# A change to a kernel

A Trainium2 kernel in Tile. Each change is traced through the code before it is run; then its result is given, and at the end why.

## The inputs

From the reference program:

~~~python
D_MODEL = 1024
BATCH = 1
SEQ = 256
DEPTH = 2
BRANCH_WIDTH = D_MODEL // 2
N_BRANCHES = 3
A_HEAD_DIM = 64
A_HEADS = BRANCH_WIDTH // A_HEAD_DIM
IDX_HEADS = 4
IDX_DIM = 64
INDEX_TOPK = 256
B_HEAD_DIM = 64
B_HEADS = BRANCH_WIDTH // B_HEAD_DIM
C_HEAD_DIM = 128
C_HEADS = BRANCH_WIDTH // C_HEAD_DIM
CONV_WIDTH = 4
DELTA_CHUNK = 64
Q_BLOCK = 128
ROPE_THETA = 500000.0
ROT_DIM = A_HEAD_DIM // 4
FFN_DIM = 2 * D_MODEL
NORM_EPS = 1e-6
L2_EPS = 1e-6
IN_SIZES = (
    A_HEADS * A_HEAD_DIM,
    A_HEAD_DIM,
    A_HEAD_DIM,
    IDX_HEADS * IDX_DIM,
    IDX_DIM,
    IDX_HEADS,
    3 * BRANCH_WIDTH,
    B_HEADS,
    3 * BRANCH_WIDTH,
    BRANCH_WIDTH,
    C_HEADS,
    C_HEADS,
    N_BRANCHES * D_MODEL,
)
IN_DIM = 7636
kernel_name = 'hybrid_dsa_fox_gdn_macaron'
_drawn_inputs = setup_inputs
def setup_inputs(seed: int = 0) -> dict:
    key = jax.random.key(seed)
    ks = jax.random.split(key, 24)
    f32 = jnp.float32
    def nrm(k, shape, scale):
        return jax.random.normal(k, shape, f32) * scale
    def gain(k, shape):
        return 1.0 + 0.02 * jax.random.normal(k, shape, f32)
    dt = jnp.exp(jax.random.uniform(ks[10], (DEPTH, C_HEADS), f32, np.log(0.001), np.log(0.1)))
    return {
        'x': nrm(ks[0], (BATCH, SEQ, D_MODEL), 1.0),
        'ffn1_norm': gain(ks[1], (DEPTH, D_MODEL)),
        'ffn1_w_in': nrm(ks[2], (DEPTH, D_MODEL, 2 * FFN_DIM), D_MODEL ** -0.5),
        'ffn1_w_out': nrm(ks[3], (DEPTH, FFN_DIM, D_MODEL), FFN_DIM ** -0.5),
        'mix_norm': gain(ks[4], (DEPTH, D_MODEL)),
        'w_in': nrm(ks[5], (DEPTH, D_MODEL, IN_DIM), D_MODEL ** -0.5),
        'b_gate': nrm(ks[6], (DEPTH, N_BRANCHES * D_MODEL), 0.1),
        'b_forget': 3.0 + nrm(ks[7], (DEPTH, B_HEADS), 0.5),
        'conv_w': nrm(ks[8], (DEPTH, CONV_WIDTH, 3 * BRANCH_WIDTH), CONV_WIDTH ** -0.5),
        'a_log': jnp.log(jax.random.uniform(ks[9], (DEPTH, C_HEADS), f32, 1.0, 16.0)),
        'dt_bias': dt + jnp.log(-jnp.expm1(-dt)),
        'delta_norm': gain(ks[11], (DEPTH, C_HEAD_DIM)),
        'w_branch_a': nrm(ks[12], (DEPTH, BRANCH_WIDTH, D_MODEL), BRANCH_WIDTH ** -0.5),
        'w_branch_b': nrm(ks[13], (DEPTH, BRANCH_WIDTH, D_MODEL), BRANCH_WIDTH ** -0.5),
        'w_branch_c': nrm(ks[14], (DEPTH, BRANCH_WIDTH, D_MODEL), BRANCH_WIDTH ** -0.5),
        'w_out': nrm(ks[15], (DEPTH, D_MODEL, D_MODEL), D_MODEL ** -0.5),
        'ffn2_norm': gain(ks[16], (DEPTH, D_MODEL)),
        'ffn2_w_in': nrm(ks[17], (DEPTH, D_MODEL, 2 * FFN_DIM), D_MODEL ** -0.5),
        'ffn2_w_out': nrm(ks[18], (DEPTH, FFN_DIM, D_MODEL), FFN_DIM ** -0.5),
        'final_norm': gain(ks[19], (D_MODEL,)),
    }
def setup_inputs(seed=0):
    import zlib
    import numpy as np
    out = dict(_drawn_inputs(seed))
    spreads = {}
    factors = {'ffn1_norm': 2.71, 'delta_norm': 5.07, 'ffn2_norm': 4.522, 'final_norm': 2.841}
    for name, (base, spread) in spreads.items():
        noise = np.random.default_rng([zlib.crc32(name.encode()), seed]).standard_normal(out[name].shape)
        drawn = base * np.exp(spread * noise) if base else spread * noise
        out[name] = jnp.asarray(drawn.astype(out[name].dtype))
    for name, factor in factors.items():
        out[name] = (out[name] * factor).astype(out[name].dtype)
    return out
~~~

## The kernel

This version passes the check below. Parts that the changes do not touch are left out, as marked.

~~~python
from contextlib import ExitStack
import numpy as np
import concourse.bass as bass
import concourse.tile as tile
from concourse import mybir
from concourse._compat import with_exitstack
F32 = mybir.dt.float32
F32R = mybir.dt.float32r
AF = mybir.ActivationFunctionType
OP = mybir.AluOpType
AX = mybir.AxisListType
P = 128
D = 1024
T = 256
KD = D // P
DEPTH = 2
FFN = 2 * D
BW = D // 2
CD = 128
EPS = 1e-6
L2_EPS = 1e-6
NEG = -1e30
GONE = -3e38
TOPK = T // 4
UK = 2
UN = 512
SCOLS = 468
S_IQ, S_IK, S_AK, S_AV, S_IW, S_BF, S_CB, S_CA = 0, 256, 320, 384, 448, 452, 460, 464
LEVELS = (16,)
C_ID, C_TRI, C_MASK, C_MASKT, C_LVL = 0, 128, 384, 640, 768
C_ROPE = C_LVL + 128 * len(LEVELS)
C_SEL = C_ROPE + 32
C_D16 = C_SEL + 10
C_O16 = C_D16 + 128
C_E16 = C_O16 + 128
N_CONST = C_E16 + 16
P_NORM, P_CONV = 0, 24
N_PAR = 72
R_DN, R_ALOG, R_DT, R_BF = 0, 128, 132, 136
N_ROW = 144
LOG1P = [1.0 / (2 * i + 1) for i in range(9)]
CP = 0.6
CADD = 1
SEQ = (("g", 0), ("g", 1), ("b", 0), ("g", 2), ("b", 1), ("b", 2))
PACE = 0.6
OFF = 1000
EOFF = 1000
GD = 3.0
LIM = 3.0
class Engine:
    def __init__(self, emit, engine, fixed, per):
        self.emit, self.engine, self.fixed, self.per, self.t = emit, engine, fixed, per, 0.0
    def __getattr__(self, name):
        f = getattr(self.engine, name)
        def call(*args, **kw):
            aps = [a for a in (*args, *kw.values()) if hasattr(a, "shape")]
            n = max(int(np.prod(a.shape[1:])) for a in aps)
# ... lines 58 to 68 left out
class Emit:
# ... lines 70 to 77 left out
        self.V = Engine(self, nc.vector, 0.07, 0.00104)
        self.S = Engine(self, nc.scalar, 0.1, 0.00083)
        self.G = Engine(self, nc.gpsimd, 0.1, 0.0022)
        self.tasks = []
        self.raw, self.parts = {}, {}
        self.dma_i = self.split_i = self.used = 0
    def issue_dma(self):
        i = self.dma_i
        if i < len(self.units):
            ap, n = self.units[i]
            r = self.raw_pool.tile([P, UK, UN], F32, name=f"raw{i}", tag="raw")
            self.nc.sync.dma_start(r[:, :, :n], ap)
            self.raw[i] = r
            self.dma_i += 1
    def split(self):
# ... lines 93 to 97 left out
        hi = self.hl_pool.tile([P, UK, UN], F32R, name=f"hi{i}", tag="hi")
        lo = self.hl_pool.tile([P, UK, UN], F32R, name=f"lo{i}", tag="lo")
        with self.tc.high_priority(offset=OFF):
            self.S.activation(hi[:, :, :n], r[:, :, :n], AF.Copy)
            self.V.tensor_tensor(lo[:, :, :n], r[:, :, :n], hi.bitcast(F32)[:, :, :n], op=OP.subtract)
        self.parts[i] = (hi, lo)
        self.split_i += 1
        self.issue_dma()
    def next_unit(self):
        while self.split_i < min(self.used + self.n_hl, len(self.units)):
            self.split()
        self.used += 1
        return self.parts.pop(self.used - 1)
    def mm(self, out, lhsT, rhs, start=True, stop=True, cost=0.218):
        self.nc.tensor.matmul(out, lhsT, rhs, start=start, stop=stop, skip_group_check=True)
        self.t += cost
    def tr(self, out, in_, ident):
        self.nc.tensor.transpose(out, in_, ident)
        self.t += 0.11
    def add(self, gen, rank=0, pace=PACE):
        task = [self.t, gen, self.t, rank, pace]
        self.tasks.append(task)
        self.tasks.sort(key=lambda a: a[3])
        return task
    def run(self, gen):
        task = self.add(gen)
        self.step(task)
        return task
    def step(self, task):
        self.fin, self.chain, self.last = self.t, self.t, None
        try:
            d = next(task[1]) or 0.0
            task[2] = max(task[2], self.fin + 0.25) + d
            task[0] = self.t + task[4] * max(task[2] - self.t, 0.0)
        except StopIteration:
            self.tasks = [a for a in self.tasks if a is not task]
    def live(self, task):
        return any(a is task for a in self.tasks)
    def tick(self):
        for task in list(self.tasks):
            if max(self.V.t, self.S.t) > self.t + self.limit:
                return
            if task[0] <= self.t and self.live(task):
                self.step(task)
    def finish(self, task):
        while self.live(task):
            self.step(task)
    def finish_all(self):
        while self.tasks:
            self.step(min(self.tasks, key=lambda a: a[0]))
@with_exitstack
def trunk_kernel(ctx: ExitStack, tc: tile.TileContext, x, consts, par, rows, bgate, fnorm,
# ... lines 150 to 153 left out
    cp = ctx.enter_context(tc.tile_pool(name="cp", bufs=1))
    rawp = ctx.enter_context(tc.tile_pool(name="rawp", bufs=4))
    hlp = ctx.enter_context(tc.tile_pool(name="hlp", bufs=3))
    wk = ctx.enter_context(tc.tile_pool(name="wk", bufs=2))
    dp = ctx.enter_context(tc.tile_pool(name="dp", bufs=2, space=bass.MemoryType.DRAM))
    ps = ctx.enter_context(tc.tile_pool(name="ps", bufs=4, space=bass.MemoryType.PSUM))
    pa = ctx.enter_context(tc.tile_pool(name="pa", bufs=2, space=bass.MemoryType.PSUM))
    pc = ctx.enter_context(tc.tile_pool(name="pc", bufs=2, space=bass.MemoryType.PSUM))
# ... lines 162 to 178 left out
    E = Emit(tc, rawp, hlp, units, 4, 3)
    V, S, G = E.V, E.S, E.G
    xs = cp.tile([P, 2, D], F32, name="xs")
    for tb in range(2):
        nc.sync.dma_start(xs[:, tb, :], x[tb])
    cst = cp.tile([P, N_CONST], F32, name="cst")
    nc.scalar.dma_start(cst, consts)
    prm = cp.tile([P, DEPTH, N_PAR], F32, name="prm")
    nc.scalar.dma_start(prm, par)
    for _ in range(4):
        E.issue_dma()
    row = cp.tile([P, DEPTH, N_ROW], F32, name="row")
    nc.scalar.dma_start(row, bass.AP(tensor=rows.tensor, offset=rows.offset,
                                     ap=[[0, P], [N_ROW, DEPTH], [1, N_ROW]]))
    ident = cst[:, C_ID:C_ID + P]
    tri1 = cst[:, C_TRI:C_TRI + 2 * P]
    ones = cst[:, C_TRI + P:C_TRI + 2 * P]
    mask = cst[:, C_MASK:C_MASK + 2 * P]
    maskT = cst[:, C_MASKT:C_MASKT + P]
    mhalf = cp.tile([P, 8], F32, name="mhalf")
    V.memset(mhalf, -0.5)
    phalf = cp.tile([P, 8], F32, name="phalf")
    V.memset(phalf, 0.5)
    has_m = any(p == "m" for p, _ in phases)
    if has_m:
        ohr = cp.tile([P, 8], F32R, name="ohr")
        V.tensor_copy(ohr, cst[:, C_SEL + 2:C_SEL + 10])
    def k4(name, dt=F32):
        return wk.tile([P, 1024], dt, name=name, tag="k4", bufs=21)
    def ktiles(name, n):
        return [v3(k4(name, F32R), 4) for _ in range(n)]
    def kt(s, k, n=1):
        return s[k // 4][:, k % 4, :] if n == 1 else s[k // 4][:, k % 4:k % 4 + n, :]
    def kt32(s, k, n=1):
        a = s[k // 4].bitcast(F32)
        return a[:, k % 4, :] if n == 1 else a[:, k % 4:k % 4 + n, :]
    def v3(t, a):
        return t.rearrange("p (a b) -> p a b", a=a)
    def sumsq(ssq, n):
        for tb in range(2):
            sq = wk.tile([P, 512], F32, name="sq", tag="k2", bufs=6)
            S.activation(sq, xs[:, tb, n * 512:(n + 1) * 512], AF.Square,
                                 accum_out=ssq[:, tb, n:n + 1])
    def rms(ssq):
        r = wk.tile([P, 2], F32, name="rstd", tag="rstd", bufs=2)
        V.tensor_tensor(r, ssq[:, :, 0], ssq[:, :, 1], op=OP.add)
        V.tensor_scalar(r, r, 1.0 / D, EPS, op0=OP.mult, op1=OP.add)
        G.tensor_tensor(out=r, in0=r, in1=mhalf[:, :2], op=OP.pow)
        return r
    def x_half(nrm, n, xh, xl, ssq):
        sumsq(ssq, n)
        yield
        for j in range(2):
            pt = (pa if j else pc).tile([P, 2, T], F32, name="xt", tag="s")
# ... lines 233 to 236 left out
            for i in range(2):
# ... lines 238 to 240 left out
                V.scalar_tensor_tensor(kt(xl, k), pt[:, i, :], gain, kt32(xh, k),
                                               op0=OP.mult, op1=OP.subtract)
    def new_xt():
        xh, xl = ktiles("xh", 2), ktiles("xl", 2)
        ssq = wk.tile([P, 2, 2], F32, name="ssq", tag="ssq", bufs=2)
        return xh, xl, ssq
    def form_a(pt, sh, sl, ks, wh, wl, n, first, last):
        for tb in range(2):
            t0 = tb * P
            for i in range(UK):
                k = ks + i
                a, b = first and i == 0, last and i == UK - 1
                E.mm(pt[tb][:, :n], kt(sh, k)[:, t0:t0 + P], wh[:, i, :n], a, False, 0.216)
                E.mm(pt[tb][:, :n], kt(sh, k)[:, t0:t0 + P], wl[:, i, :n], False, False, 0.216)
                E.mm(pt[tb][:, :n], kt(sl, k)[:, t0:t0 + P], wh[:, i, :n], False, b, 0.216)
                E.tick()
    def form_b(pt, sh, sl, ks, wh, wl, first, last):
        for m in range(4):
            o = pt[m // 2][:, (m % 2) * T:(m % 2 + 1) * T]
            m0 = m * P
            for i in range(UK):
                k = ks + i
                a, b = first and i == 0 and m % 2 == 0, last and i == UK - 1
                E.mm(o, wh[:, i, m0:m0 + P], kt(sh, k), a, False, 0.109)
                E.mm(o, wh[:, i, m0:m0 + P], kt(sl, k), False, False, 0.109)
                E.mm(o, wl[:, i, m0:m0 + P], kt(sh, k), False, b, 0.109)
            E.tick()
    def banks(name):
        return [ps.tile([P, 512], F32, name=name, tag="mm") for _ in range(2)]
    def gemm(sh, sl, form, n=UN, need=()):
        pt = banks("pt")
        for u in range(KD // UK):
            wh, wl = E.next_unit()
            for uu, task in need:
                if uu == u:
                    E.finish(task)
            if form == "a":
                form_a(pt, sh, sl, u * UK, wh, wl, n, u == 0, u == KD // UK - 1)
            else:
                form_b(pt, sh, sl, u * UK, wh, wl, u == 0, u == KD // UK - 1)
        return pt
    def ffn_act(pt, c, rs, hh, hl):
        h = []
        for tb in range(2):
            th = wk.tile([P, T], F32, name="th", tag="k1", bufs=5)
            S.activation(th, pt[tb][:, :T], AF.Tanh, scale=rs[:, 2 + tb:3 + tb])
            a = wk.tile([P, T], F32, name="ha", tag="k1", bufs=5)
            V.scalar_tensor_tensor(a, th, 1.0, pt[tb][:, :T], op0=OP.add, op1=OP.mult)
            b = wk.tile([P, T], F32, name="hb", tag="k1", bufs=5)
# ... lines 290 to 292 left out
        tp = (pa if c % 2 else pc).tile([P, 2, T], F32, name="hT", tag="s")
# ... lines 294 to 296 left out
        S.activation(kt(hh, 2 * c, 2), tp, AF.Copy)
        V.tensor_tensor(kt(hl, 2 * c, 2), tp, kt32(hh, 2 * c, 2), op=OP.subtract)
    def norm_gain(i, l):
        return prm[:, l, P_NORM + 8 * i:P_NORM + 8 * (i + 1)]
    def next_norm(pi):
        if pi + 1 < len(phases):
            p, l = phases[pi + 1]
            return norm_gain({"f1": 0, "m": 1, "f2": 2}[p], l)
        return None
    def ffn(pi, st):
# ... lines 307 to 311 left out
        for c in range(8):
            need = [(0, tasks[0]), (2, tasks[1])] if c == 0 else ()
            pt = gemm(xh, xl, "a", need=need)
            if c == 0:
                r = rms(ssq)
                rs = wk.tile([P, 6], F32, name="rs", tag="rs")
# ... lines 318 to 325 left out
                wh, wl = E.next_unit()
                E.finish(htask[u])
                form_a(pt, hh, hl, u * UK, wh, wl, UN, u == 0, u == 7)
            for tb in range(2):
                xn = xs[:, tb, n * 512:(n + 1) * 512]
                V.scalar_tensor_tensor(xn, pt[tb], 0.5, xn, op0=OP.mult, op1=OP.add)
            if nxt is not None:
                ntasks.append(E.run(x_half(nxt, n, new[0], new[1], new[2])))
            else:
                sumsq(new[2], n)
        return (*new, ntasks)
    def k2(name):
        return wk.tile([P, 512], F32, name=name, tag="k2", bufs=6)
    def tiny(name, n, bufs=2):
        return wk.tile([P, n], F32, name=name, tag="t_" + name, bufs=bufs)
    def rows_bc(r, name):
        pt = pa.tile([P, 512], F32, name="bc", tag="s")
        for tb in range(2):
            E.tr(pt[:, tb * P:(tb + 1) * P], r[:, tb:tb + 1].to_broadcast([P, P]), ident)
        o = wk.tile([P, T], F32, name=name, tag=name, bufs=1)
        S.activation(o, pt[:, :T], AF.Copy)
        return o
    def conv_evac(pt, xpad, rbc):
        for j in range(2):
            V.tensor_tensor(xpad[:, 2 * j:2 * j + 2, 3:], v3(pt[j], 2),
                                    rbc[:, None, :].to_broadcast([P, 2, T]), op=OP.mult)
    def conv(xpad, cw, blk, fm):
        f = v3(fm, 4)
        for m in range(4):
            w = lambda i: cw[:, 4 * (blk + m) + i:4 * (blk + m) + i + 1]
            S.activation(f[:, m, :], xpad[:, m, 0:T], AF.Copy, scale=w(0))
            for i in range(1, 4):
# ... lines 358 to 360 left out
        for j in range(2):
            s = slice(j * 512, (j + 1) * 512)
            th = k2("cth")
            S.activation(th, fm[:, s], AF.Tanh)
            V.scalar_tensor_tensor(fm[:, s], th, 1.0, fm[:, s], op0=OP.add, op1=OP.mult)
            yield
    def gates_small(l, sm, gd):
        rw = row[:, l]
        bc = lambda a, b: rw[:, None, a:b].to_broadcast([P, 2, b - a])
        z = tiny("z", 24)
        zv = v3(z, 2)
        V.tensor_tensor(zv[:, :, :8], sm[:, :, S_BF:S_BF + 8], bc(R_BF, R_BF + 8), op=OP.add)
        V.tensor_tensor(zv[:, :, 8:], sm[:, :, S_CA:S_CA + 4], bc(R_DT, R_DT + 4), op=OP.add)
        V.tensor_scalar(zv[:, :, :8], zv[:, :, :8], -1.0, None, op0=OP.mult)
        e = tiny("e", 24)
        V.scalar_tensor_tensor(e, z, -1.0, z, op0=OP.mult, op1=OP.max)
        S.activation(e, e, AF.Exp, scale=-1.0)
        bt = gd["beta"] = tiny("beta", 8)
        S.activation(v3(bt, 2), sm[:, :, S_CB:S_CB + 4], AF.Tanh, scale=0.5)
        ea = tiny("ea", 4)
        S.activation(ea, rw[:, R_ALOG:R_ALOG + 4], AF.Exp)
        V.tensor_scalar(bt, bt, 1.0, 0.5, op0=OP.add, op1=OP.mult)
        s = tiny("s", 24)
        V.tensor_scalar(s, e, 2.0, None, op0=OP.add)
        V.reciprocal(s, s)
        V.tensor_tensor(s, s, e, op=OP.mult)
        s2 = tiny("s2", 24)
        V.tensor_tensor(s2, s, s, op=OP.mult)
        p = tiny("p", 24)
        V.tensor_scalar(p, s2, LOG1P[-1], None, op0=OP.mult)
        for c in LOG1P[-2:0:-1]:
            V.scalar_tensor_tensor(p, p, c, s2, op0=OP.add, op1=OP.mult)
        V.scalar_tensor_tensor(p, p, 1.0, s, op0=OP.add, op1=OP.mult)
        V.tensor_scalar(z, z, 0.0, None, op0=OP.max)
        V.scalar_tensor_tensor(p, p, 2.0, z, op0=OP.mult, op1=OP.add)
        pv = v3(p, 2)
        lf = gd["lf"] = tiny("lf", 256, 1)
        V.tensor_scalar(lf.rearrange("p (t a h) -> p t a h", t=2, a=16),
                                pv[:, :, None, :8].to_broadcast([P, 2, 16, 8]), -1.0, None, op0=OP.mult)
        g = tiny("g", 8)
        V.scalar_tensor_tensor(v3(g, 2), pv[:, :, 8:], -1.0, ea[:, None, :].to_broadcast([P, 2, 4]),
                                       op0=OP.mult, op1=OP.mult)
        yield GD
        pt = pc.tile([P, 512], F32, name="gc", tag="s")
        E.mm(pt[:, 0:8], tri1[:, :P], g, True, True)
        E.mm(pt[:, 8:12], ones, g[:, 0:4], False, True)
        gc, ngc = gd["gc"], gd["ngc"] = tiny("gc", 12), tiny("ngc", 8)
        V.tensor_copy(gc, pt[:, 0:12])
        V.tensor_scalar(ngc, gc[:, :8], -1.0, None, op0=OP.mult)
        eg = gd["eg"] = tiny("eg", 12)
        S.activation(eg, gc, AF.Exp)
        kd = gd["kdec"] = tiny("kdec", 4)
        V.tensor_tensor(kd, gc[:, 8:12], gc[:, 0:4], op=OP.subtract)
        S.activation(kd, kd, AF.Exp)
    def branch_c(l, qkv, gd, hh, hl, need):
# ... lines 416 to 418 left out
        q4, kk4, vv4 = v3(fq, 4), v3(fk, 4), v3(fv, 4)
        ssk = tiny("ssk", 8)
        eT = []
        for t in range(2):
            pt = pc.tile([P, 512], F32, name="gr", tag="s")
            for h in range(4):
                E.tr(pt[:, h * P:(h + 1) * P], gd["gc"][:, 4 * t + h:4 * t + h + 1].to_broadcast([P, P]), ident)
            e = k2("eT")
            V.tensor_tensor(v3(e, 4), v3(pt, 4), maskT[:, None, :].to_broadcast([P, 4, P]), op=OP.add)
            for h in range(4):
                c = 4 * t + h
# ... lines 430 to 432 left out
            yield
        nT, wT = k4("nT"), k4("wT")
        sc = tiny("sc", 8)
        junk = tiny("junk", P)
        for t in range(2):
            for hp in range(2):
                pt = pc.tile([P, 2, 2, P], F32, name="gq", tag="s")
# ... lines 440 to 447 left out
                                                   accum_out=ssk[:, c:c + 1])
                c = 4 * t + 2 * hp
                s = sc[:, c:c + 2]
                V.tensor_scalar(ssk[:, c:c + 2], ssk[:, c:c + 2], L2_EPS, None, op0=OP.add)
                V.reciprocal(s, ssk[:, c:c + 2])
                V.tensor_tensor(s, s, gd["beta"][:, c:c + 2], op=OP.mult)
                for i in range(2):
                    ee = eT[t][:, (2 * hp + i) * P:(2 * hp + i + 1) * P]
                    for j, dst in ((0, nT), (1, wT)):
                        V.scalar_tensor_tensor(dst[:, (c + i) * P:(c + i + 1) * P], pt[:, i, j, :],
                                                       sc[:, c + i:c + i + 1], ee, op0=OP.mult, op1=OP.mult)
                yield
        rk = tiny("rk", 8)
        G.tensor_tensor(out=rk, in0=ssk, in1=phalf, op=OP.pow)
        kdf = tiny("kdf", 4)
        V.tensor_tensor(kdf, gd["kdec"], sc[:, :4], op=OP.mult)
        aq = tiny("aq", 8)
        for t in range(2):
            pt = pc.tile([P, 512], F32, name="qt", tag="s")
            for h in range(4):
                E.tr(pt[:, h * P:(h + 1) * P], q4[:, h, t * P:(t + 1) * P], ident)
            for h in range(4):
                c = 4 * t + h
                S.activation(junk, pt[:, h * P:(h + 1) * P], AF.Square, accum_out=aq[:, c:c + 1])
            yield
        V.tensor_scalar(aq, aq, L2_EPS, CD * EPS, op0=OP.add, op1=OP.mult)
        rv, kd = k4("rv"), k2("kd")
        for t in range(2):
            pt = pc.tile([P, 512], F32, name="vt", tag="s")
            for h in range(4):
                E.tr(pt[:, h * P:(h + 1) * P], vv4[:, h, t * P:(t + 1) * P], ident)
            for h in range(4):
                c = 4 * t + h
                S.activation(rv[:, c * P:(c + 1) * P], pt[:, h * P:(h + 1) * P], AF.Copy,
                                     scale=rk[:, c:c + 1])
            yield
        pt = pc.tile([P, 512], F32, name="kt", tag="s")
        for h in range(4):
            E.tr(pt[:, h * P:(h + 1) * P], kk4[:, h, 0:P], ident)
        for h in range(4):
            S.activation(kd[:, h * P:(h + 1) * P], pt[:, h * P:(h + 1) * P], AF.Copy, scale=kdf[:, h:h + 1])
        yield
        Z, X, T1 = k4("Z"), k4("X"), k4("T1")
        half = lambda a, t: a[:, t * 512:(t + 1) * 512]
        nd, nb, zc = k4("nd"), [k4("nb") for _ in range(2)], tiny("zc", P, 1)
        for t in range(2):
            V.tensor_tensor(v3(half(nd, t), 4), v3(half(nT, t), 4),
                            cst[:, None, C_O16:C_O16 + P].to_broadcast([P, 4, P]), op=OP.mult)
        cp16 = tiny("cp16", P, 1)
        V.tensor_reduce(v3(cp16, 8), nd.rearrange("p (q k r) -> p q r k", q=8, k=8), axis=AX.X, op=OP.add)
        G.tensor_copy(v3(zc, 8), cst[:, None, C_E16:C_E16 + 16].to_broadcast([P, 8, 16]))
        dr = dp.tile([P, P], F32, name="dr", tag="dr")
        nc.sync.dma_start(dr, cp16)
        for i in range(2):
            nc.sync.dma_start(nb[i], bass.AP(tensor=dr.tensor, offset=dr.offset + i * 1024,
                                               ap=[[2048, 8], [0, 16], [1, 1024]]))
        yield 4.0
        zv = v3(zc, 8)
        tmp = tiny("ztmp", P, 1)
        for m in range(15):
            k = 15 - m
            G.tensor_tensor(out=v3(tmp, 8)[:, :, :k], in0=nb[m // 8].rearrange("p (m q r) -> p m q r", m=8, q=8)[:, m % 8, :, m + 1:],
                            in1=zv[:, :, m:m + 1].to_broadcast([P, 8, k]), op=OP.mult)
            G.tensor_tensor(out=zv[:, :, m + 1:], in0=zv[:, :, m + 1:], in1=v3(tmp, 8)[:, :, :k], op=OP.subtract)
            if m % 4 == 3:
                yield
        for t in range(2):
            V.tensor_tensor(half(Z, t).rearrange("p (q k r) -> p q k r", q=4, k=8),
                            zv[:, 4 * t:4 * t + 4, None, :].to_broadcast([P, 4, 8, 16]),
                            cst[:, None, C_D16:C_D16 + P].rearrange("p o (k r) -> p o k r", k=8).to_broadcast([P, 4, 8, 16]),
                            op=OP.mult)
            V.transpose(half(X, t), half(Z, t))
        for t in range(2):
            pt = pc.tile([P, 512], F32, name="t1", tag="s")
            for h in range(4):
                c = 4 * t + h
                E.mm(pt[:, h * P:(h + 1) * P], nT[:, c * P:(c + 1) * P], X[:, c * P:(c + 1) * P])
            V.tensor_tensor(v3(half(T1, t), 4), v3(pt, 4),
                            cst[:, None, C_LVL:C_LVL + P].to_broadcast([P, 4, P]), op=OP.mult)
            yield
        for t in range(2):
            pt = pc.tile([P, 512], F32, name="dz", tag="s")
            for h in range(4):
                c = 4 * t + h
                E.mm(pt[:, h * P:(h + 1) * P], T1[:, c * P:(c + 1) * P], Z[:, c * P:(c + 1) * P])
            V.tensor_tensor(half(Z, t), half(Z, t), pt, op=OP.subtract)
            V.transpose(half(X, t), half(Z, t))
            yield
        nv, xv, zv8, tv = v3(nT, 8), v3(X, 8), v3(Z, 8), v3(T1, 8)
        for b in (32, 64):
            tops = range(0, P, 2 * b)
            for src in range(2):
                for r0 in tops:
                    top, bot = slice(r0, r0 + b), slice(r0 + b, r0 + 2 * b)
                    pt = pc.tile([P, 512], F32, name="lv", tag="s")
# ... lines 543 to 553 left out
            if b == 32:
                pt = pc.tile([P, 512], F32, name="xz", tag="s")
# ... lines 556 to 559 left out
                yield
        vh, o = T1, X
        St = k2("St")
        def solve(t):
            pt = pc.tile([P, 512], F32, name="vh", tag="s")
            for h in range(4):
                c = 4 * t + h
                E.mm(pt[:, h * P:(h + 1) * P], Z[:, c * P:(c + 1) * P], rv[:, c * P:(c + 1) * P])
            S.activation(half(vh, t), pt, AF.Copy)
        def wv(t):
            pt = pc.tile([P, 512], F32, name="wv", tag="s")
            for h in range(4):
                c = 4 * t + h
                E.mm(pt[:, h * P:(h + 1) * P], wT[:, c * P:(c + 1) * P], vh[:, c * P:(c + 1) * P])
            return pt
        solve(0)
        yield
        pt = pc.tile([P, 512], F32, name="st", tag="s")
# ... lines 578 to 580 left out
        pt = wv(0)
        V.tensor_copy(half(o, 0), pt)
        yield
        pt = pc.tile([P, 512], F32, name="ks", tag="s")
        for h in range(4):
            E.mm(pt[:, h * P:(h + 1) * P], kk4[:, h, P:T], St[:, h * P:(h + 1) * P])
        eks = k2("eks")
        for h in range(4):
            S.activation(eks[:, h * P:(h + 1) * P], pt[:, h * P:(h + 1) * P], AF.Copy,
                                 scale=gd["eg"][:, 4 + h:5 + h])
        V.tensor_tensor(half(rv, 1), half(rv, 1), eks, op=OP.subtract)
        pt = pc.tile([P, 512], F32, name="qs", tag="s")
        for h in range(4):
# ... lines 594 to 600 left out
        pt = wv(1)
        V.tensor_tensor(half(o, 1), half(o, 1), pt, op=OP.add)
        so = tiny("so", 8)
        for c in range(8):
            S.activation(junk, o[:, c * P:(c + 1) * P], AF.Square, accum_out=so[:, c:c + 1])
        V.scalar_tensor_tensor(so, so, 1.0 / CD, aq, op0=OP.mult, op1=OP.add)
        G.tensor_tensor(out=so, in0=so, in1=mhalf, op=OP.pow)
# ... lines 608 to 612 left out
        for j in range(2):
            pt = pc.tile([P, 2, T], F32, name="yc", tag="s")
# ... lines 615 to 620 left out
            S.activation(kt(hh, 8 + 2 * j, 2), pt, AF.Copy)
            V.tensor_tensor(kt(hl, 8 + 2 * j, 2), pt, kt32(hh, 8 + 2 * j, 2), op=OP.subtract)
    def rope(t, n0, nh):
        for tb in range(2):
            v = t[:, tb, n0:n0 + 64 * nh].rearrange("p (h d) -> p h d", d=64)
            x1, x2 = v[:, :, 0:8], v[:, :, 8:16]
            c = cst[:, None, C_ROPE + 8 * tb:C_ROPE + 8 * tb + 8].to_broadcast([P, nh, 8])
            s = cst[:, None, C_ROPE + 16 + 8 * tb:C_ROPE + 24 + 8 * tb].to_broadcast([P, nh, 8])
            r = [tiny(f"rp{i}", 64).rearrange("p (h d) -> p h d", d=8)[:, :nh, :] for i in range(4)]
            for o, a, b in ((r[0], x1, c), (r[1], x2, s), (r[2], x2, c), (r[3], x1, s)):
                G.tensor_tensor(out=o, in0=a, in1=b, op=OP.mult)
            G.tensor_tensor(out=x1, in0=r[0], in1=r[1], op=OP.subtract)
            G.tensor_tensor(out=x2, in0=r[2], in1=r[3], op=OP.add)
    def softmax_pv(br, bias, score, pv, hh, hl):
# ... lines 635 to 637 left out
        def logits(j):
            b, p0, npair = jobs[j]
            n = P * (b + 1)
            L = k4("L")
            lv = L.rearrange("p (h s) -> p h s", s=n)
            nh = 2 * npair
            mx, rs = tiny("mx", 8, 3), tiny("rsum", 8, 3)
            pts = [pa.tile([P, npair, n], F32, name="lg", tag="s") for _ in range(2)]
            for i in range(npair):
                for g in range(2):
                    score(pts[g][:, i, :], rows[g], p0 + i, g, b, i == 0)
            for g in range(2):
                V.tensor_tensor(lv[:, g * npair:(g + 1) * npair, :], pts[g],
                                bias(b)[:, None, :].to_broadcast([P, npair, n]), op=OP.add)
            V.tensor_reduce(mx[:, :nh], lv, axis=AX.X, op=OP.max, negate=True)
            for h in range(nh):
# ... lines 654 to 659 left out
        def transposes(j):
            b, p0, npair = jobs[j]
            lv = pr.pop(j)
            ptt[j] = []
            for kb in range(b + 1):
                for h0 in range(0, 2 * npair, 4):
                    pt = pa.tile([P, 512], F32, name="pT", tag="s")
                    for h in range(4):
                        E.tr(pt[:, h * P:(h + 1) * P], lv[:, h0 + h, kb * P:(kb + 1) * P], ident)
                    o = k2("PT")
                    S.activation(o, pt, AF.Copy)
                    ptt[j].append(o)
        def values(j):
            b, p0, npair = jobs[j]
            pts = ptt.pop(j)
            pt = pa.tile([P, npair, P], F32, name="pv", tag="s")
# ... lines 676 to 697 left out
    def branch_a(sm, aq, hh, hl):
# ... lines 699 to 709 left out
        for tb in range(2):
            pt = pa.tile([P, 4, P], F32, name="ti", tag="s")
# ... lines 712 to 719 left out
        for b in range(2):
            n = P * (b + 1)
            r = k4("rel")
            for g in range(2):
                pt = pa.tile([P, 2, T], F32, name="ix", tag="s")
# ... lines 725 to 728 left out
            sc = wk.tile([P, T], F32, name="score", tag="k1", bufs=5)
# ... lines 730 to 743 left out
            bb = wk.tile([P, T], F32, name="selb", tag=f"selb{b}", bufs=1)
# ... lines 745 to 747 left out
            if b == 0:
                for tb in range(2):
                    pt = pa.tile([P, 4, P], F32, name="tq", tag="s")
# ... lines 751 to 753 left out
        def score(o, rr, p, g, b, first):
            E.mm(o, qv[rr, p, b * P:(b + 1) * P], iv[rr, 3, :P * (b + 1)], first, True, cost=0.217 * (b + 1))
        def pv(pt, rows, pe, po, p0, npair, kb, first, last):
            for rr, m in zip(rows, (pe, po)):
                E.mm(pt[rr].rearrange("p a b -> p (a b)"), sm[:, kb, S_AV:S_AV + 64], m, first, last,
                     cost=0.12 * npair)
        yield from softmax_pv(0, lambda b: bias[b][:, :P * (b + 1)], score, pv, hh, hl)
    def branch_b(gd, bq, bk, bv, hh, hl, after):
        E.finish(after)
        pt = pa.tile([P, 512], F32, name="cc", tag="s")
# ... lines 764 to 766 left out
        cr = wk.tile([P, T], F32R, name="cr", tag="cr", bufs=1)
        cq = wk.tile([P, T], F32R, name="cq", tag="cq", bufs=1)
        ct = wk.tile([P, T], F32, name="ct", tag="ct", bufs=1)
        V.tensor_copy(cq, pt[:, 0:T])
        V.tensor_scalar(ct, cq.bitcast(F32), cst[:, C_SEL:C_SEL + 1], None, op0=OP.mult)
        V.scalar_tensor_tensor(cr, pt[:, 0:T], cst[:, C_SEL + 1:C_SEL + 2], ct,
                                       op0=OP.mult, op1=OP.subtract)
        yield
        qv, kv, vv = v3(bq, 4), v3(bk, 4), v3(bv, 2)
        def score(o, rr, p, g, b, first):
            n = P * (b + 1)
            h = 2 * p + g
            E.mm(o, qv[rr, p, b * P:(b + 1) * P], kv[rr, p, :n], first, False, cost=0.217 * (b + 1))
            E.mm(o, ohr[rr, h:h + 1].to_broadcast([64, P]), cr[rr, :n], False, True, cost=0.109)
        def pv(pt, rows, pe, po, p0, npair, kb, first, last):
            for i in range(npair):
                for g, m in enumerate((pe, po)):
                    h = 2 * (p0 + i) + g
                    E.mm(pt[rows[g], i, :], vv[:, kb, 64 * h:64 * h + 64], m[:, i * P:(i + 1) * P],
                         first and i == 0, last, cost=0.135)
        yield from softmax_pv(1, lambda b: mask[:, P * (1 - b):], score, pv, hh, hl)
    def mixer(pi, st):
        xh, xl, ssq, tasks = st
# ... lines 790 to 792 left out
        cw = wk.tile([P, 48], F32, name="cw", tag="cw", bufs=1)
        S.mul(cw, prm[:, l, P_CONV:P_CONV + 48], 0.5)
        xpads = wk.tile([P, 2, 4, T + 3], F32, name="xpads", tag="mrg", bufs=1)
# ... lines 796 to 798 left out
        for c in range(3):
            pt = gemm(xh, xl, "b", need=[(0, tasks[0]), (2, tasks[1])] if c == 0 else ())
            if c == 0:
                r = rms(ssq)
                r8 = tiny("r8", 2)
                V.tensor_scalar(r8, r, 0.125, None, op0=OP.mult)
                rbc = rows_bc(r, "rbc")
                rbc8 = wk.tile([P, T], F32, name="rbc8", tag="rbc8", bufs=1)
                G.tensor_scalar(rbc8, rbc, 0.125, None, op0=OP.mult)
            xpad = xpads[:, c % 2]
            with tc.high_priority(offset=EOFF):
                conv_evac(pt, xpad, rbc)
                fm = k4("fm" + "qkv"[c])
            need.append(E.run(conv(xpad, cw, 4 * c, fm)))
            qkv.append(fm)
        pt = gemm(xh, xl, "a", n=SCOLS)
        sm = wk.tile([P, 2, SCOLS], F32, name="sm", tag="sm", bufs=1)
        with tc.high_priority(offset=EOFF):
            for tb in range(2):
                S.activation(sm[:, tb, :], pt[tb][:, :SCOLS], AF.Copy, scale=r[:, tb:tb + 1])
        need.append(E.run(gates_small(l, sm, gd)))
        if CADD == 0:
            tcc = E.add(branch_c(l, qkv, gd, hh, hl, need), -1, CP)
        pt = gemm(xh, xl, "a")
        aq = k4("aq")
        with tc.high_priority(offset=EOFF):
            for tb in range(2):
                S.activation(v3(aq, 2)[:, tb, :], pt[tb], AF.Copy, scale=r8[:, tb:tb + 1])
        if CADD == 1:
            tcc = E.add(branch_c(l, qkv, gd, hh, hl, need), -1, CP)
        ta = E.run(branch_a(sm, v3(aq, 2), hh, hl))
        if CADD == 2:
            tcc = E.add(branch_c(l, qkv, gd, hh, hl, need), -1, CP)
        pt = gemm(xh, xl, "a")
        zs = gd["zs"] = k4("zs")
        with tc.high_priority(offset=EOFF):
            for tb in range(2):
                z = zs[:, tb * 512:(tb + 1) * 512]
                S.activation(z, pt[tb], AF.Copy, scale=r[:, tb:tb + 1])
                th = k2("zth")
                S.activation(th, z, AF.Tanh, scale=0.5)
                V.scalar_tensor_tensor(z, th, 1.0, z, op0=OP.add, op1=OP.mult)
                dn = row[:, l, None, R_DN:R_DN + P].to_broadcast([P, 4, P])
                V.scalar_tensor_tensor(v3(z, 4), v3(z, 4), 0.5, dn, op0=OP.mult, op1=OP.mult)
        if CADD == 3:
            tcc = E.add(branch_c(l, qkv, gd, hh, hl, need), -1, CP)
        bqk = []
        for i in range(2):
            pt = gemm(xh, xl, "b")
            o = k4("bqk")
            with tc.high_priority(offset=EOFF):
                for j in range(2):
                    V.tensor_tensor(v3(o[:, j * 512:(j + 1) * 512], 2), v3(pt[j], 2),
                                            (rbc8, rbc)[i][:, None, :].to_broadcast([P, 2, T]), op=OP.mult)
            bqk.append(o)
        pt = gemm(xh, xl, "a")
        bv = k4("bv")
        with tc.high_priority(offset=EOFF):
            for tb in range(2):
                S.activation(v3(bv, 2)[:, tb, :], pt[tb], AF.Copy, scale=r[:, tb:tb + 1])
        tbb = E.add(branch_b(gd, bqk[0], bqk[1], bv, hh, hl, ta))
        m = wk.tile([P, 2, D], F32, name="mrg", tag="mrg", bufs=1)
        mt = []
        mh, ml = [None] * 2, [None] * 2
        def m_half(n):
            yield
            mh[n], ml[n] = ktiles("mh", 1)[0], ktiles("ml", 1)[0]
            for j in range(2):
                pt = (pa if j else pc).tile([P, 2, T], F32, name="mt", tag="s")
                for i in range(2):
                    k = 4 * n + 2 * j + i
                    for tb in range(2):
                        E.tr(pt[:, i, tb * P:(tb + 1) * P], m[:, tb, k * P:(k + 1) * P], ident)
                k = 4 * n + 2 * j
                S.activation(kt(mh, k, 2), pt, AF.Copy, scale=0.5)
                V.scalar_tensor_tensor(kt(ml, k, 2), pt, 0.5, kt32(mh, k, 2), op0=OP.mult, op1=OP.subtract)
        gates = [[], [], []]
        def gate(br):
            for n in range(2):
                bg = k2("bg")
                nc.sync.dma_start(bg, bass.AP(tensor=bgate.tensor,
                                                offset=bgate.offset + l * 3 * D + br * D + n * 512,
                                                ap=[[0, P], [1, 512]]))
                pt = gemm(xh, xl, "a")
                tt = wk.tile([P, 2, 512], F32, name="gate", tag="gate", bufs=4)
                with tc.high_priority(offset=EOFF):
                    for tb in range(2):
                        V.scalar_tensor_tensor(tt[:, tb, :], pt[tb], r[:, tb:tb + 1], bg, op0=OP.mult, op1=OP.add)
                        S.activation(tt[:, tb, :], tt[:, tb, :], AF.Tanh, scale=0.5)
                gates[br].append(tt)
        def branch(br):
            ts = gates[br]
            E.finish((ta, tbb, tcc)[br])
            for n in range(2):
                pt = banks("pbr")
                for u in range(2):
                    wh, wl = E.next_unit()
                    form_a(pt, hh, hl, 4 * br + UK * u, wh, wl, UN, u == 0, u == 1)
                with tc.high_priority(offset=EOFF):
                    for tb in range(2):
                        mm = m[:, tb, n * 512:(n + 1) * 512]
                        if br == 0:
                            V.scalar_tensor_tensor(mm, ts[n][:, tb, :], 1.0, pt[tb], op0=OP.add, op1=OP.mult)
                        else:
                            tmp = k2("mtmp")
                            V.scalar_tensor_tensor(tmp, ts[n][:, tb, :], 1.0, pt[tb], op0=OP.add, op1=OP.mult)
                            V.tensor_tensor(mm, mm, tmp, op=OP.add)
                if br == 2:
                    mt.append(E.run(m_half(n)))
        for kind, br in SEQ:
            (gate if kind == "g" else branch)(br)
        new = new_xt()
        po = [banks("pmo") for _ in range(2)]
# ... lines 912 to 921 left out
                    if n == 0:
                        ntasks = [E.run(x_half(nxt, 0, *new)) if nxt is not None else sumsq(new[2], 0)]
        ntasks.append(E.run(x_half(nxt, 1, *new)) if nxt is not None else sumsq(new[2], 1))
        return (*new, ntasks)
    first = new_xt()
    g0 = norm_gain({"f1": 0, "m": 1, "f2": 2}[phases[0][0]], phases[0][1])
    st = (*first, [E.run(x_half(g0, n, *first)) for n in range(2)])
    for pi, (p, l) in enumerate(phases):
        st = ffn(pi, st) if p != "m" else mixer(pi, st)
    E.finish_all()
    r = rms(st[2])
    for n in range(2):
        gf = wk.tile([P, 512], F32, name="gf", tag="k2", bufs=6)
        nc.sync.dma_start(gf, bass.AP(tensor=fnorm.tensor, offset=fnorm.offset + n * 512, ap=[[0, P], [1, 512]]))
        for tb in range(2):
            o = wk.tile([P, 512], F32, name="of", tag="k2", bufs=6)
            V.scalar_tensor_tensor(o, xs[:, tb, n * 512:(n + 1) * 512], r[:, tb:tb + 1], gf,
                                           op0=OP.mult, op1=OP.mult)
            (nc.sync if tb else nc.scalar).dma_start(out[tb, :, n * 512:(n + 1) * 512], o)
def pack(w, n=UN):
    lead = w.shape[:-2]
    k, c = w.shape[-2:]
    w = w.reshape(*lead, k // (UK * P), UK, P, c // n, n)
    a = len(lead)
    return np.ascontiguousarray(w.transpose(*range(a), a + 3, a, a + 2, a + 1, a + 4))
def pack_ffn_in(w):
    l, k, c = w.shape
    w = w.reshape(l, k, 2, 8, c // 16).transpose(0, 1, 3, 2, 4).reshape(l, k, c)
    return pack(w)
def shape_consts():
# ... lines 952 to 962 left out
    c[:, C_D16:C_D16 + P] = i[:, None] // 16 == i[None, :] // 16
    c[:, C_O16:C_O16 + P] = c[:, C_D16:C_D16 + P] - np.eye(P)
    c[:, C_E16:C_E16 + 16] = i[:, None] % 16 == i[None, :16]
    pos = np.arange(T, dtype=np.float32)
    inv = np.power(np.float32(500000.0), -np.arange(0, 16, 2, dtype=np.float32) / np.float32(16))
# ... lines 968 to 978 left out
def layout(inp):
# ... lines 980 to 983 left out
    par[:, :, P_CONV:] = a["conv_w"].reshape(DEPTH, 4, 12, P).transpose(3, 0, 2, 1).reshape(P, DEPTH, 48)
    rows = np.concatenate([a["delta_norm"], a["a_log"], a["dt_bias"], a["b_forget"]], axis=1)
    w = a["w_in"]
    o = np.cumsum([0, 512, 64, 64, 256, 64, 4, 1536, 8, 1536, 512, 4, 4, 3072])
    col = lambda i: w[:, :, o[i]:o[i + 1]]
    wms = pack(np.concatenate([col(3), col(4), col(1), col(2), col(5), col(7), col(10), col(11)], axis=2), SCOLS)[:, 0]
    wmx = pack(np.concatenate([col(8), col(0), col(6), col(9), col(12)], axis=2))
    wbr = np.stack([pack(a["w_branch_" + n]) for n in "abc"], axis=1)
    return {
        "x": a["x"].reshape(2, P, D), "consts": shape_consts(), "par": par, "rows": rows,
# ... lines 994 to 998 left out
def kernel(**inputs):
# ... lines 1000 to 1003 left out
    for name, v in layout(inputs).items():
        v = np.ascontiguousarray(v)
        arrays[f"in_{name}"] = v
        args[name] = nc.dram_tensor(f"in_{name}", v.shape, mybir.dt.from_np(v.dtype), kind="ExternalInput").ap()
    out = nc.dram_tensor("out_0", (2, P, D), F32, kind="ExternalOutput").ap()
# ... lines 1009 to 1013 left out
~~~

## The check

Each version is built for the chip and then run in the instruction-level simulator with its race detector on. The run must end, and the outputs must be finite and agree with the reference within bounds. A version can fail by a data race, a semaphore race, a deadlock, NaN or inf, wrong values, a read of memory that it has not written, or a refusal by the build. The simulator fills memory that was never written with NaN and refuses most reads of bytes that still belong to an earlier tile. Tile gives a tile its slot at its first write; tiles of one tag take their slots in the order in which the code first writes them, while other ready work may be reordered; a deadlock over slots is found when the kernel is built.

## Change 1, to the kernel above

~~~diff
--- before.py
+++ after.py
@@ -39,10 +39,13 @@
 R_DN, R_ALOG, R_DT, R_BF = 0, 128, 132, 136
 N_ROW = 144
 LOG1P = [1.0 / (2 * i + 1) for i in range(9)]
-CP = 0.6
-CADD = 1
+CP = 0.3
+K2 = 6
+K4 = 21
+GB = 2
+CADD = 3
 SEQ = (("g", 0), ("g", 1), ("b", 0), ("g", 2), ("b", 1), ("b", 2))
-PACE = 0.6
+PACE = 1.2
 OFF = 1000
 EOFF = 1000
 GD = 3.0
@@ -204,7 +207,7 @@
         ohr = cp.tile([P, 8], F32R, name="ohr")
         V.tensor_copy(ohr, cst[:, C_SEL + 2:C_SEL + 10])
     def k4(name, dt=F32):
-        return wk.tile([P, 1024], dt, name=name, tag="k4", bufs=21)
+        return wk.tile([P, 1024], dt, name=name, tag="k4", bufs=K4)
     def ktiles(name, n):
         return [v3(k4(name, F32R), 4) for _ in range(n)]
     def kt(s, k, n=1):
@@ -216,7 +219,7 @@
         return t.rearrange("p (a b) -> p a b", a=a)
     def sumsq(ssq, n):
         for tb in range(2):
-            sq = wk.tile([P, 512], F32, name="sq", tag="k2", bufs=6)
+            sq = wk.tile([P, 512], F32, name="sq", tag="k2", bufs=K2)
             S.activation(sq, xs[:, tb, n * 512:(n + 1) * 512], AF.Square,
                                  accum_out=ssq[:, tb, n:n + 1])
     def rms(ssq):
@@ -335,7 +338,7 @@
                 sumsq(new[2], n)
         return (*new, ntasks)
     def k2(name):
-        return wk.tile([P, 512], F32, name=name, tag="k2", bufs=6)
+        return wk.tile([P, 512], F32, name=name, tag="k2", bufs=K2)
     def tiny(name, n, bufs=2):
         return wk.tile([P, n], F32, name=name, tag="t_" + name, bufs=bufs)
     def rows_bc(r, name):
@@ -457,6 +460,20 @@
                         V.scalar_tensor_tensor(dst[:, (c + i) * P:(c + i + 1) * P], pt[:, i, j, :],
                                                        sc[:, c + i:c + i + 1], ee, op0=OP.mult, op1=OP.mult)
                 yield
+        half = lambda a, t: a[:, t * 512:(t + 1) * 512]
+        nd, nb, zc = k4("nd"), [k4("nb") for _ in range(2)], tiny("zc", P, 1)
+        for t in range(2):
+            V.tensor_tensor(v3(half(nd, t), 4), v3(half(nT, t), 4),
+                            cst[:, None, C_O16:C_O16 + P].to_broadcast([P, 4, P]), op=OP.mult)
+        cp16 = tiny("cp16", P, 1)
+        V.tensor_reduce(v3(cp16, 8), nd.rearrange("p (q k r) -> p q r k", q=8, k=8), axis=AX.X, op=OP.add)
+        G.tensor_copy(v3(zc, 8), cst[:, None, C_E16:C_E16 + 16].to_broadcast([P, 8, 16]))
+        dr = dp.tile([P, P], F32, name="dr", tag="dr")
+        nc.sync.dma_start(dr, cp16)
+        for i in range(2):
+            nc.sync.dma_start(nb[i], bass.AP(tensor=dr.tensor, offset=dr.offset + i * 1024,
+                                               ap=[[2048, 8], [0, 16], [1, 1024]]))
+        yield
         rk = tiny("rk", 8)
         G.tensor_tensor(out=rk, in0=ssk, in1=phalf, op=OP.pow)
         kdf = tiny("kdf", 4)
@@ -487,21 +504,6 @@
         for h in range(4):
             S.activation(kd[:, h * P:(h + 1) * P], pt[:, h * P:(h + 1) * P], AF.Copy, scale=kdf[:, h:h + 1])
         yield
-        Z, X, T1 = k4("Z"), k4("X"), k4("T1")
-        half = lambda a, t: a[:, t * 512:(t + 1) * 512]
-        nd, nb, zc = k4("nd"), [k4("nb") for _ in range(2)], tiny("zc", P, 1)
-        for t in range(2):
-            V.tensor_tensor(v3(half(nd, t), 4), v3(half(nT, t), 4),
-                            cst[:, None, C_O16:C_O16 + P].to_broadcast([P, 4, P]), op=OP.mult)
-        cp16 = tiny("cp16", P, 1)
-        V.tensor_reduce(v3(cp16, 8), nd.rearrange("p (q k r) -> p q r k", q=8, k=8), axis=AX.X, op=OP.add)
-        G.tensor_copy(v3(zc, 8), cst[:, None, C_E16:C_E16 + 16].to_broadcast([P, 8, 16]))
-        dr = dp.tile([P, P], F32, name="dr", tag="dr")
-        nc.sync.dma_start(dr, cp16)
-        for i in range(2):
-            nc.sync.dma_start(nb[i], bass.AP(tensor=dr.tensor, offset=dr.offset + i * 1024,
-                                               ap=[[2048, 8], [0, 16], [1, 1024]]))
-        yield 4.0
         zv = v3(zc, 8)
         tmp = tiny("ztmp", P, 1)
         for m in range(15):
@@ -511,6 +513,7 @@
             G.tensor_tensor(out=zv[:, :, m + 1:], in0=zv[:, :, m + 1:], in1=v3(tmp, 8)[:, :, :k], op=OP.subtract)
             if m % 4 == 3:
                 yield
+        Z, X, T1 = k4("Z"), k4("X"), k4("T1")
         for t in range(2):
             V.tensor_tensor(half(Z, t).rearrange("p (q k r) -> p q k r", q=4, k=8),
                             zv[:, 4 * t:4 * t + 4, None, :].to_broadcast([P, 4, 8, 16]),
@@ -875,12 +878,12 @@
         gates = [[], [], []]
         def gate(br):
             for n in range(2):
-                bg = k2("bg")
+                bg = wk.tile([P, 512], F32, name="bg", tag="bg", bufs=2)
                 nc.sync.dma_start(bg, bass.AP(tensor=bgate.tensor,
                                                 offset=bgate.offset + l * 3 * D + br * D + n * 512,
                                                 ap=[[0, P], [1, 512]]))
                 pt = gemm(xh, xl, "a")
-                tt = wk.tile([P, 2, 512], F32, name="gate", tag="gate", bufs=4)
+                tt = wk.tile([P, 2, 512], F32, name="gate", tag="gate", bufs=GB)
                 with tc.high_priority(offset=EOFF):
                     for tb in range(2):
                         V.scalar_tensor_tensor(tt[:, tb, :], pt[tb], r[:, tb:tb + 1], bg, op0=OP.mult, op1=OP.add)
@@ -931,10 +934,10 @@
     E.finish_all()
     r = rms(st[2])
     for n in range(2):
-        gf = wk.tile([P, 512], F32, name="gf", tag="k2", bufs=6)
+        gf = wk.tile([P, 512], F32, name="gf", tag="k2", bufs=K2)
         nc.sync.dma_start(gf, bass.AP(tensor=fnorm.tensor, offset=fnorm.offset + n * 512, ap=[[0, P], [1, 512]]))
         for tb in range(2):
-            o = wk.tile([P, 512], F32, name="of", tag="k2", bufs=6)
+            o = wk.tile([P, 512], F32, name="of", tag="k2", bufs=K2)
             V.scalar_tensor_tensor(o, xs[:, tb, n * 512:(n + 1) * 512], r[:, tb:tb + 1], gf,
                                            op0=OP.mult, op1=OP.mult)
             (nc.sync if tb else nc.scalar).dma_start(out[tb, :, n * 512:(n + 1) * 512], o)
~~~

### Trace

**Step 1. The diff, hunk by hunk.**
- Constants: `CP` 0.6 to 0.3, `PACE` 0.6 to 1.2, `CADD` 1 to 3. New `K2 = 6`, `K4 = 21`, `GB = 2`. `SEQ` is a context line, unchanged.
- `k4`, `sumsq`, `k2`, `gf`, `of`: literals 21 and 6 become `K4` and `K2`; tags "k4" and "k2" keep their counts.
- `branch_c`: the block writing `nd`, `cp16`, `zc`, `dr`, `nb` moves up, before `rk`. Its `yield 4.0` becomes `yield`. `Z, X, T1 = k4(...)` moves below the `ztmp` loop.
- `gate`: `bg` moves from tag "k2" to its own tag "bg" with 2 slots; `tt`, tag "gate", goes from 4 slots to `GB`, which is 2.

**Step 2. The moved block: is every name and byte ready?** `nT` is fully written by the loop over `t`, `hp`, `i` that now stands just above: c runs 0, 2, 4, 6 with i in 0, 1, so columns 0 to 1023 are covered. `half` is defined at the top of the moved block, before its first use. `cst` is loaded at the start. `cp16` is written whole by `V.tensor_reduce` (8 x 16 = 128 columns), then goes to `dr`. The loads of `nb[i]` read `dr` at `i * 1024` with `[[2048, 8], [0, 16], [1, 1024]]`: the highest offset is 1024 + 7 x 2048 + 1023 = 16383, the last element of a 128 x 128 tile. The order from the `dr` store to the loads is a DRAM dependency on a pool tile; that code is the same three calls in the same order, and Tile's access history generates the semaphore. The Trainium skill says a DMA that reads what an earlier one wrote must wait for the earlier one's semaphore, on its DMA page; the access through `dr.tensor` is what the tracking rests on, and the diff alters none of it. No fault found here.

**Step 3. Are `Z`, `X`, `T1` still written before they are read?** Their first use is `V.tensor_tensor(half(Z, t)...)`, directly after the new line. `V.transpose(half(X, t), half(Z, t))` follows, and `T1` is written by the `C_LVL` multiply. The intervening `ztmp` loop names none of the three. Closed.

**Step 4. Operand rules.** The moved GpSimd instruction, `G.tensor_copy(v3(zc, 8), cst...)`, touches SBUF only; `G.tensor_tensor(out=rk...)` reads `ssk` and `phalf`, also SBUF. No new PSUM access arises. The shapes are those of the old block.

**Step 5. Space.** "gate" gives back 2 x 4 KiB per partition, and "bg" takes 2 x 2 KiB. The pool shrinks by 4 KiB. Closed.

**Step 6. `CADD = 3`: is `tcc` defined?** `if CADD == 3:` stands after the `zs` gemm and assigns `tcc`, before `branch(2)` calls `E.finish((ta, tbb, tcc)[br])`. `gd["zs"]` is set before that. Closed on names. The order in which k4 tiles are first written changes with this and with the paces; part of the allocations stands in omitted lines of `branch_c`, `branch_a` and `softmax_pv`, so 21 slots cannot be counted out here.

**Step 7. "bg" with two slots.** Each `gate` call makes two tiles, read by the `tt` additions of the same n. Tile k+2 waits for those reads of tile k. Whether that is harmless depends on `tt` being writable, which is the next step.

**Step 8. "gate" with two slots: when is a slot given back?** The walk follows `SEQ`.
- `gate(0)`: n = 0 writes tile g00 in slot 0, n = 1 writes g01 in slot 1. Both go into `gates[0]`.
- `gate(1)`: n = 0 needs a slot for g10. Both are held.
- `branch(0)` comes third. It reads `ts[n][:, tb, :]` with `ts = gates[0]`.

So the last reader of g00 is `V.scalar_tensor_tensor(mm, ts[n][:, tb, :], 1.0, pt[tb], ...)` of `branch(0)`, n = 0. With four slots, g10 and g11 would fit beside g00 and g01. With two, g10 must wait for `branch(0)`.

**Step 9. Can `branch(0)` run ahead of the blocked `gate(1)`?** Waiting alone is not a deadlock, since other ready work may be reordered. The reader needs `pt = banks("pbr")`, two tiles of tag "mm" from `ps`, which has `bufs=4`. The tag's sequence of first writes is:
- `gate(0)`: n = 0 two tiles, n = 1 two tiles. Their readers write g00 and g01 and complete, so all four slots are freed.
- `gate(1)`, n = 0: two "mm" tiles, written by `form_a`. Their only reader is the addition that writes g10.
- `gate(1)`, n = 1: two more "mm" tiles, read by the addition that writes g11.
- `branch(0)`, n = 0: two "pbr" tiles.

Tiles of one tag are first written in code order. The four `gate(1)` banks therefore come before "pbr", and they fill all four slots. A "pbr" bank needs one of them released, meaning that g10's addition has read it.

**Step 10. Is the circle closed?** g10's addition needs a "gate" slot. That slot is g00's or g01's, released only after `branch(0)` reads it. That read takes `pt[tb]` of "pbr" as an operand. "pbr" needs an "mm" slot, which needs g10's addition. The edges form a cycle: g10 write, g00 release, pbr matmul, "mm" release, g10 write.

**Step 11. Ways out.** Could g10's slot come from g01 instead? Its reader is `branch(0)` n = 1, later still. Could tasks run by `E.tick` release anything? They use `pa` and `pc` banks, with tag "s", and never tag "gate" or "mm" in the printed lines. `tc.high_priority` changes order, not the number of slots. Could "bg" stop the second gemm and spare two banks? No: a bg wait blocks only the `bg` DMA and the addition, while the matmuls of n = 1 precede "pbr" in tag order either way. The `nn` of `E.finish(ta)` in `branch(0)` concerns only tasks. No way out remains.

**Step 12. Correction to step 11.** The name there should be `E.finish((ta, tbb, tcc)[br])`; the conclusion is the same.

**Step 13. Weighing.** The cycle between tags "gate" and "mm" depends on no timing: two slots, four live gate tiles and four banks fix it. The k4 order under the new `CADD` is a possible further wait and could not be counted. The moved block reads sound. The forecast is that the build finds a slot cycle when scheduling the first mixer's `gate(1)`, and stops there.

Verdict before the run: it deadlocks (chance of passing: 3 in 100).

### Result

The version deadlocked.

~~~text
DeadlockException: Deadlock detected!
Tile bg_3580 (needed by I-3581, InstDMACopy from kernel.py::882) is waiting for a slot of tag 'bg' (without tag= or offset=, a tile's tag is its name) of pool 'wk' (bufs=2); all of that tag's slots are held by bg_3302, bg_3419.
Tile gate_3414 (needed by I-3415, InstTensorScalarPtr from kernel.py::70) is waiting for a slot of tag 'gate' (without tag= or offset=, a tile's tag is its name) of pool 'wk' (bufs=2); all of that tag's slots are held by gate_3164, gate_3297.
Tile hi103_3520 (needed by I-3522, InstActivation from kernel.py::70) is waiting for a slot of tag 'hi' of pool 'hlp' (bufs=3); all of that tag's slots are held by hi100_3459, hi101_3477, hi102_3502.
Tile pbr_3500 (needed by I-3508, InstMatmult from kernel.py::115) is waiting for a slot of tag 'mm' of pool 'ps' (bufs=4); all of that tag's slots are held by pt_3304, pt_3305, pt_3421, pt_3422.
Tile raw107_3524 (needed by I-3525, InstDMACopy from kernel.py::92) is waiting for a slot of tag 'raw' of pool 'rawp' (bufs=4); all of that tag's slots are held by raw103_3445, raw104_3463, raw105_3481, raw106_3506.
If the tiles on a line above must be live at the same time, raise bufs= for their tag or give some of them another tag.
  line 1012, in kernel: with tile.TileContext(nc, schedule_with_timeline_sim=True) as tc:
~~~

## Trying a fix

Steps 8 to 10 found this cycle: `gate_3164` and `gate_3297` fill "gate", `gate_3414` waits, and `pt_3304`, `pt_3305`, `pt_3421`, `pt_3422` keep "mm" from `pbr_3500`. `GB = 2` sets it off. One more gate slot frees two banks for "pbr".

~~~diff
--- before.py
+++ after.py
@@ -43,5 +43,5 @@
 K2 = 6
 K4 = 21
-GB = 2
+GB = 3
 CADD = 3
 SEQ = (("g", 0), ("g", 1), ("b", 0), ("g", 2), ("b", 1), ("b", 2))
~~~

Third slot takes g10, so its two banks go to "pbr". `branch(0)`, n = 0, then reads g00 and frees a slot for g11. The same walk holds for g20 and g21 against `branch(1)`. Three gate tiles and two bg tiles take 16 KiB, the space of the former four gate tiles. The main risk is a k4 wait under `CADD = 3`, although the message names no k4 tile. Chance of passing: 83 in 100.

The patched version passed the check.

The pass confirms that a third "gate" slot breaks the cycle, and that no deadlock over k4 slots lay behind it under `CADD = 3`; the patched version was not run on a chip. The patch cures the fault and gives up one of the two gate slots that the change had saved, so the pool ends at the earlier size for "gate" and "bg" together. `GB = 4` would also leave room for g11 before `branch(0)`, for 4 KiB more. The moved block was tested only together with the rest.

## Why change 1 failed

The deciding rule comes from the message and the check's slot order: a tag's tiles take slots in code order, and a slot is freed only after its tile's last use, here a read. A reader that must free the slot the writers wait for can then never run if it needs a slot of another tag whose slots are all held by tiles that the waiting writers have still to read, and no other slot of either tag can come free. In the kernel before the change, `bufs=4` on "gate" protected the same `SEQ`.

On a chip. The build stops while the instructions are being ordered, so no program exists and nothing reaches a chip.

The trace in hindsight. The verdict of a deadlock was right, and by the real cause. Steps 8 to 10 decided it.

Recounted: the gate and bg sizes, the highest `nb` offset 16383 and the four banks agree with the code. Step 11's slip over `E.finish` is corrected in step 12.

Step 11 says tasks never use tag "mm" in the printed lines, which leaves omitted lines open; the message shows "mm" held only by `pt` tiles. Step 6 left the k4 order uncounted. The message lists no k4 wait, and the patched version keeps `CADD = 3`, `K4 = 21` and both paces.

Step 13 counts four live gate tiles, but the build needs only three slots: with three, g10 can be written, which is enough to free two banks.

To carry over. When a change cuts a tag's slots, list in issue order which tiles are written before the first one's last reader, then check whether that reader waits, directly or through slots of other tags, for a writer that is itself waiting for a slot.
